# Two feed-forward layers around a gated three-branch attention mixer with norms

A Trainium2 kernel in Tile, and a series of changes to it. Each change is traced through the code, then its result is given.

`run` calls `ffn1`, `mixer` and `ffn2` in turn. The feed-forward layers form their products as seven block products per step, with fp32 operands split into a high and a low float32r part, and `evac` in `ffn_out` adds the PSUM results into `hT` or `hacc`. At the end of `ffn1` the sums of squares go through TensorE and `rsqrt`, which writes the row scales into `self.R`, while `ahead` starts the first mixer projections. `mixer` walks 12 attention units; while one runs, the projections of the next and a share of the gate columns fill in, and `self.R` scales every projection. Pools with tagged slots (among them `cp`, `up`, `mp`, and eight PSUM banks in `pp`) hold all tiles, and their slot waits and data dependencies order the engines.

## The inputs

The reference program's inputs, by name, type and shape:

~~~text
x: float32 [1, 1024, 1024]
meta_tokens: float32 [16, 1024]
t5_table: float32 [32, 12]
norm_ffn1: float32 [1, 1024]
w_ffn1_in: float32 [1, 1024, 5632]
w_ffn1_out: float32 [1, 2816, 1024]
norm_mix: float32 [1, 1024]
w_in: float32 [1, 1024, 3840]
lambda_q1: float32 [1, 64]
lambda_k1: float32 [1, 64]
lambda_q2: float32 [1, 64]
lambda_k2: float32 [1, 64]
subln_gain: float32 [1, 128]
natten_rpb: float32 [1, 8, 15, 31]
sink_logits: float32 [1, 8]
w_branch: float32 [1, 3, 512, 1024]
w_gate: float32 [1, 3, 1024, 1024]
w_out: float32 [1, 1024, 1024]
norm_ffn2: float32 [1, 1024]
w_ffn2_in: float32 [1, 1024, 5632]
w_ffn2_out: float32 [1, 2816, 1024]
final_norm: float32 [1024]
~~~

## The kernel

This version passes the check below. Parts that the changes do not touch are left out, as marked.

~~~python
import math
from contextlib import ExitStack
import concourse.bass as bass
import concourse.tile as tile
from concourse import mybir
from concourse.masks import make_identity
from concourse._compat import with_exitstack
F32 = mybir.dt.float32
F32R = mybir.dt.float32r
AF = mybir.ActivationFunctionType
ALU = mybir.AluOpType
P = 128
D = 1024
S = 1024
NM = 16
NT = S + NM
KT = D // P
DFF = 2816
NHT = DFF // P
EPS = 1e-6
BIG = 1e30
REL_A = 2064
REL_C = 512
REL_M = 160
NVEC = REL_A + REL_C + REL_M
WB = 128
W1 = NT // 4
W2 = S // 4
SLOT = (0, 1, 3, 4, 5, 6, 2)
class Trunk:
# ... lines 31 to 33 left out
    def setup(self):
        nc, tc, ctx, a = self.nc, self.tc, self.ctx, self.a
        self.cp = ctx.enter_context(tc.tile_pool(name="cp", bufs=1))
        self.pp = ctx.enter_context(tc.tile_pool(name="pp", bufs=1, space=bass.MemoryType.PSUM))
        self.dr = ctx.enter_context(tc.tile_pool(name="dr", bufs=1, space=bass.MemoryType.DRAM))
        cp = self.cp
        self.ident = cp.tile([P, P], F32, name="ident")
        make_identity(nc, self.ident)
        self.ones = cp.tile([P, P], F32, name="ones")
        nc.vector.memset(self.ones, 1.0)
        self.o1024 = cp.tile([P, 2], F32, name="o1024")
        nc.vector.memset(self.o1024, 1.0 / D)
        self.eps = cp.tile([P, 3], F32, name="eps")
        for i, n in enumerate((1, P, D)):
            nc.vector.memset(self.eps[:, i:i + 1], EPS * n)
        self.epsc = {n: self.eps[:, i:i + 1] for i, n in enumerate((1, P, D))}
        self.mhalf = cp.tile([P, 16], F32, name="mhalf")
        nc.vector.memset(self.mhalf, -0.5)
        self.zero16 = cp.tile([P, NM], F32, name="zero16")
        nc.vector.memset(self.zero16, 0.0)
        self.onec = cp.tile([P, NM], F32, name="onec")
        nc.vector.memset(self.onec, 1.0)
        self.R = cp.tile([P, NT], F32, name="R")
        self.gT = cp.tile([P, 25], F32, name="gT")
        self.g08 = cp.tile([P, 1], F32, name="g08")
        self.lamc = cp.tile([P, 2], F32, name="lamc")
        self.nsink = cp.tile([P, 8], F32, name="nsink")
        self.t15 = cp.tile([P, 8], F32, name="t15")
        self.h1d = self.dr.tile([KT, P, S], F32, name="h1d")
        self.h2t = self.dr.tile([8, P, D], F32, name="h2t")
        self.opd = self.dr.tile([3, 2, 7, P, 4 * W1], F32, name="opd")
        self.actd = self.dr.tile([NHT, P, S], F32, name="actd")
        self.optd = self.dr.tile([3, 2, 7, P, 1024], F32, name="optd")
        self.yd = self.dr.tile([12, P, S], F32, name="yd")
        self.gd = self.dr.tile([3 * KT, P, S], F32, name="gd")
        self.vecd = self.dr.tile([12, NVEC], F32, name="vecd")
        self.repA = self.dr.tile([P, 4 * REL_A], F32, name="repA")
        self.repC = self.dr.tile([P, 8 * (REL_C + REL_M)], F32, name="repC")
        self.rpbd = self.dr.tile([120, WB], F32, name="rpbd")
        self.repB = self.dr.tile([64, 120 * WB], F32, name="repB")
    BANKS = {"d": 1, "s": 3, "t": 3, "o": 1}
    DT = "stdstost"
    def ps(self, tag):
        return self.pp.tile([P, 512], F32, tag="ps_" + tag, name="ps_" + tag, bufs=self.BANKS[tag])
    def psd(self):
        tag = self.DT[self.rr % len(self.DT)]
        self.rr += 1
        return self.ps(tag)
    def copy_r(self, out, in_, scale=1.0):
        self.nc.scalar.activation(out, in_, AF.Copy, scale=scale)
    def sub(self, out, a, b):
        self.nc.vector.tensor_tensor(out=out, in0=a, in1=b, op=ALU.subtract)
    def sub_pool(self, out, a, b):
        self.nc.gpsimd.tensor_tensor(out=out, in0=a, in1=b, op=ALU.subtract)
    KORD = (0, 1, 2, 4, 5, 6, 3, 7)
    def wcols(self, w, col, sub=None, raw=None):
        nc, wp = self.nc, self.wp
        if raw is None:
            raw = wp.tile([P, D], F32, tag="wr", name="wr", bufs=1)
# ... lines 93 to 95 left out
    def wsplit(self, raw, sub=None):
        H, L = (self.up.tile([P, 512], F32R, tag=tag, name=tag, bufs=4) for tag in ("wH", "wL"))
# ... lines 98 to 101 left out
    def dense(self, ps, W, XH, XL, c0, n, nk=KT):
        mm = self.nc.tensor.matmul
        order = self.KORD if nk == KT else range(nk)
        for i, k in enumerate(order):
            H, L = W[k // 4]
# ... lines 107 to 110 left out
    pre = {}
    def ahead(self, W, col, chunks, tags):
        for (c0, n), tag in zip(chunks, tags):
            self.pre[col, c0] = ps = self.ps(tag)
            self.dense(ps, W, self.uh, self.ul, c0, n)
# ... lines 116 to 121 left out
    def wfirst(self, col):
        W = self.W0.pop(col, None)
        return self.wcols(self.w_in, col, self.sub_pool) if W is None else W
    def new_u(self):
        self.uh = [self.up.tile([P, NT], F32R, tag=f"uh{k}", name=f"uh{k}") for k in range(KT)]
        self.ul = [self.up.tile([P, NT], F32R, tag=f"ul{k}", name=f"ul{k}") for k in range(KT)]
    def split_u(self, k, h, gcol, c0, n):
        g = self.gT[:, gcol + k:gcol + k + 1]
        self.nc.scalar.activation(self.uh[k][:, c0:c0 + n], h, AF.Copy, scale=g)
        self.nc.vector.scalar_tensor_tensor(
            out=self.ul[k][:, c0:c0 + n], in0=h, scalar=g, in1=self.uh[k][:, c0:c0 + n].bitcast(F32),
            op0=ALU.mult, op1=ALU.subtract)
    def rstd_rows(self, r, blocks, pool):
        nc = self.nc
        i = 0
        while i < len(blocks):
            grp = [blocks[i]]
            while i + len(grp) < len(blocks) and len(grp) < 3 and blocks[i + len(grp)][2] == P and grp[0][2] == P:
                grp.append(blocks[i + len(grp)])
            n = grp[0][2]
            w = n * len(grp)
            dg = pool.tile([P, w], F32, tag="dg" if w <= P else "lt", name="dg", bufs=2 if w <= P else 1)
            for q, (b, c0, _) in enumerate(grp):
                nc.vector.tensor_scalar_mul(dg[:n, q * n:(q + 1) * n], self.ident[:n, :n], r[:n, b:b + 1])
            ps = self.psd()
            nc.tensor.matmul(ps[:, :w], self.ones[:n, :], dg[:n, :w], start=True, stop=True)
            c0 = grp[0][1]
            nc.scalar.copy(self.R[:, c0:c0 + w], ps[:, :w])
            i += len(grp)
    def stats_from_rows(self, ssum, pool, blocks, base):
        nc = self.nc
        ps = self.psd()
        for b, c0, n in blocks:
            nc.tensor.matmul(ps[:n, 2 * b:2 * b + 2], ssum[:, c0 - base:c0 - base + n], self.o1024,
                             start=True, stop=True)
        v = pool.tile([P, 16], F32, tag="stv", name="stv")
        r = pool.tile([P, 16], F32, tag="str", name="str")
        i = 0
        while i < len(blocks):
            b, n = blocks[i][0], blocks[i][2]
            k = 1
            while i + k < len(blocks) and blocks[i + k][2] == n:
                k += 1
            cs = slice(b, b + k)
            nc.vector.tensor_scalar_add(v[:n, cs], ps[:n, 2 * b:2 * b + 2 * k:2], EPS)
            nc.gpsimd.tensor_tensor(out=r[:n, cs], in0=v[:n, cs], in1=self.mhalf[:n, 0:k], op=ALU.pow)
            i += k
        self.rstd_rows(r, blocks, pool)
    def rsqrt(self, r, t, ps, n):
        nc = self.nc
        nc.scalar.activation(r, ps, AF.Ln, bias=self.epsc[1], scale=1.0 / n)
        nc.scalar.activation(r, r, AF.Exp, scale=-0.5)
        nc.scalar.activation(t, r, AF.Square)
        nc.vector.scalar_tensor_tensor(out=t, in0=ps, scalar=self.epsc[n], in1=t, op0=ALU.add, op1=ALU.mult)
        nc.vector.tensor_scalar(out=t, in0=t, scalar1=-0.5 / n, scalar2=1.5, op0=ALU.mult, op1=ALU.add)
        nc.vector.tensor_mul(r, r, t)
    def load_gains(self, pool):
        nc, a = self.nc, self.a
        cs = pool.tile([32, P], F32, tag="dg", name="cs", bufs=2)
        for i, n in enumerate(("norm_ffn1", "norm_mix", "norm_ffn2")):
            nc.scalar.dma_start(out=cs[8 * i:8 * i + 8], in_=a[n][0].rearrange("(k p) -> k p", p=P))
        nc.scalar.dma_start(out=cs[24:25], in_=a["subln_gain"])
        pg = self.psd()
        nc.tensor.transpose(pg[:, :25], cs[:25, :], self.ident[:25, :25])
        nc.vector.tensor_copy(self.gT, pg[:, :25])
        nc.vector.tensor_scalar_mul(self.g08, pg[:, 24:25], 1.0 - 0.2)
    def load_x(self, pool, hT, blocks):
        nc, a = self.nc, self.a
        for b, c0, n in blocks:
            p1, th, tl = self.slot_tags(pool, 1, 6 if b == 8 else b % 7)
            xt = p1.tile([P, D], F32, tag=tl, name="xt")
# ... lines 193 to 205 left out
            sq = p1.tile([P, D], F32, tag=th, name="sq0")
            st = pool.tile([P, 2], F32, tag="st", name="st", bufs=4)
# ... lines 208 to 212 left out
    BW = 384
    def bias_steps(self, pool):
        nc, a = self.nc, self.a
        def lam():
            lt = pool.tile([P, 4, 64], F32, tag="lt", name="lt")
            for i, n in enumerate(("lambda_q1", "lambda_k1", "lambda_q2", "lambda_k2")):
                nc.gpsimd.dma_start(out=lt[:, i, :], in_=a[n].broadcast_to([P, 64]))
            ls = pool.tile([P, 2], F32, tag="st", name="ls", bufs=4)
# ... lines 221 to 224 left out
            le = pool.tile([P, 2], F32, tag="st", name="le", bufs=4)
# ... lines 226 to 234 left out
        def vec(c0):
            def f():
                if not box:
                    box["tab"] = pool.tile([P, 12], F32, tag="tab", name="tab")
                    nc.vector.memset(box["tab"][32:64], -BIG)
                    nc.gpsimd.dma_start(out=box["tab"][0:32], in_=a["t5_table"])
                n = min(self.BW, NVEC - c0)
                oh = pool.tile([64, self.BW], F32, tag="lt", name="oh")
                nc.gpsimd.dma_start(out=oh[0:33, :n], in_=a["onehot"][:, c0:c0 + n])
                ps = self.ps("o")
                nc.tensor.matmul(ps[:12, :n], box["tab"][0:33, :], oh[0:33, :n], start=True, stop=True)
                v = pool.tile([12, self.BW], F32, tag="lt", name="v")
                nc.vector.tensor_scalar_mul(v[:, :n], ps[:12, :n], -1.0)
                nc.gpsimd.dma_start(out=self.vecd[:, c0:c0 + n], in_=v[:, :n])
# ... lines 249 to 257 left out
        def rpb():
            rt = pool.tile([120, WB], F32, tag="lt", name="rt")
# ... lines 260 to 275 left out
    def bslot(self, pool, b, i, w):
        pool, th, tl = self.slot_tags(pool, b, i)
        return (pool.tile([P, 4 * w], F32R, tag=th, name=f"bh{b}{i}"),
                pool.tile([P, 4 * w], F32R, tag=tl, name=f"bl{b}{i}"))
# ... lines 280 to 285 left out
    def build_b(self, pool, bt, w, blk, h, gcol, c0, tags):
        nc = self.nc
        n = 4 * w
        b11, b12, b21 = (pool.tile([P, n], F32, tag=tag, name="bu") for tag in tags)
        p5, th, tl = self.slot_tags(pool, blk, 5)
        b22, t1 = (p5.tile([P, n], F32, tag=tag, name="bu") for tag in (th, tl))
# ... lines 292 to 313 left out
    def split_b(self, HL, src):
        H, L = HL
        self.copy_r(H, src)
        self.sub(L, src, H.bitcast(F32))
    def load_b(self, pool, b, i, w, src, nk):
        H, L = self.bslot(pool, b, i, w)
# ... lines 320 to 325 left out
    def station(self, pool, srcs, nk=4):
        nc = self.nc
        n = nk * P
        ra = self.up.tile([P, D], F32, tag="wr", name="ra")
        rb = pool.tile([P, D], F32, tag="wr2", name="rb")
# ... lines 331 to 333 left out
        s1 = pool.tile([P, 512], F32, tag="s1", name="s1")[:, :n]
        s2 = pool.tile([P, 512], F32, tag="s2", name="s2")[:, :n]
        tt = nc.gpsimd.tensor_tensor
        def mats(i):
# ... lines 338 to 342 left out
            W = self.wsplit(src)
# ... lines 344 to 347 left out
    def products(self, mats, bts, w, nk, evac, after=None):
        mm = self.nc.tensor.matmul
        for i in range(7):
            H, L = mats(i)
# ... lines 352 to 362 left out
            if after is not None:
                after(i)
    def vadd(self, out, a, b, op=ALU.add):
        self.nc.vector.tensor_tensor(out=out, in0=a, in1=b, op=op)
    def ffn_in(self, pool, w_in, bt, w, second, emit, after):
        nc = self.nc
        units = [(0, (0,)), (1, (0,)), (0, (1,)), (1, (1,))] + [(j, (0, 1)) for j in range(2, NHT)]
        for x, (j, blks) in enumerate(units):
# ... lines 371 to 376 left out
            def evac(b, i, ps):
                if i == 0:
                    ev[b] = pool.tile([P, 4, w], F32, tag=f"e{b}", name="ev")
# ... lines 380 to 400 left out
    def ffn_out(self, bt, w, srcs, build, groups, scratch, cview, done):
        nks = (4, 4, 3)
        for c, nk in enumerate(nks):
            nxt = [[None] * 7, [None] * 7]
            for n in range(4):
                def after(i):
                    for b in range(2):
                        nxt[b][i] = build(c + 1, b, i, nks[c + 1])
                ev = {}
                def evac(b, i, ps):
                    c11, c12, c21, c22 = (cview(n, r, b, q) for r in range(2) for q in range(2))
                    if i == 0:
                        ev[b] = scratch(b)
                        self.vadd(c11, c11, ps)
                        self.nc.scalar.copy(ev[b][2], ps)
                        return
                    u4, u3, u2 = ev[b]
                    pool_add = self.vadd if c == 2 and n == 3 and i == 6 else self.nc.gpsimd.tensor_add
                    if i == 1:
                        self.vadd(c11, c11, ps)
                    elif i == 2:
                        self.vadd(u2, u2, ps)
                    elif i == 3:
                        self.vadd(u3, u2, ps)
                    elif i == 4:
                        self.vadd(u4, u2, ps)
                        self.vadd(c22, c22, ps)
                        pool_add(c22, c22, u3)
                    elif i == 5:
                        self.vadd(c21, c21, ps, ALU.subtract)
                        pool_add(c21, c21, u3)
                    else:
                        self.vadd(c12, c12, ps)
                        pool_add(c12, c12, u4)
                    if c == 2:
                        done(n, b, i)
                mats = self.station(self.pool, srcs(c, n, nk), nk)
                self.products(mats, groups(bt), w, nk, evac,
                              after if n == 3 and c < 2 else None)
            bt = nxt
    def ffn1(self, hT):
# ... lines 442 to 444 left out
        with tc.tile_pool(name="f1", bufs=1, reuse_waits="tile") as pool:
# ... lines 446 to 456 left out
            def emit(j, b, g, u):
                if j > 2 and b == 0 and side:
                    side.pop(0)()
                if j % 2 == 0:
                    acts[b] = pool.tile([P, 4, w], F32, tag=f"oA{b}", name="act")
# ... lines 462 to 467 left out
                t = pool.tile([P, 4, w], F32, tag=f"oT{b}", name="tsum")
# ... lines 469 to 483 left out
            ssum = pool.tile([P, NT], F32, tag="oA1", name="ssum")
            def square(m):
                if m == 0:
                    nc.scalar.activation(ssum, hT[:, m, :], AF.Square)
                    return
                sq = pool.tile([P, NT], F32, tag=f"oT{m // 4}", name="sq")
                nc.scalar.activation(sq, hT[:, m, :], AF.Square)
                (nc.vector if m % 4 == 3 else nc.gpsimd).tensor_add(ssum, ssum, sq)
            def done(n, b, i):
                if i == 6 and b and n < 3:
                    for m in (n, n + 4):
                        nc.sync.dma_start(out=self.h1d[m], in_=hT[:, m, NM:NT])
                        square(m)
            self.pool = pool
            tc.keep_in_program_order(nc.scalar.preload_act_table_set("natural_log_exp_and_others"))
            self.ffn_out(nxt, w, srcs, build, lambda bt: [(b, [bt[b]]) for b in range(2)],
                         lambda b: pool.tile([P, 3, w], F32, tag=f"e{b}", name="ev").rearrange("p q w -> q p w"),
                         lambda n, r, b, q: hT[:, n + 4 * r, (2 * b + q) * w:(2 * b + q + 1) * w], done)
            wv, wk = [self.wcols(self.w_in, c) for c in (1024, 512)]
            self.W0 = {1024: wv, 512: wk}
            self.new_u()
            for k in self.KORD[:6]:
                self.split_u(k, hT[:, k, :], 8, 0, NT)
            chunks = [(0, 272), (272, 512), (784, 256)]
            sums = [(self.ps("t"), c0, n) for c0, n in chunks]
            def add_up(t, first, last):
                for ps, c0, n in sums:
                    nc.tensor.matmul(ps[:, :n], self.ones, t[:, c0:c0 + n], start=first, stop=last)
            add_up(ssum, True, False)
            for k, tag in ((7, "oT1"), (3, "oT0")):
                for c0, n in ((0, 272), (272, NT - 272)):
                    self.split_u(k, hT[:, k, c0:c0 + n], 8, c0, n)
                    if c0 == 0:
                        sq = pool.tile([P, NT], F32, tag=tag, name="sq")
                        nc.scalar.activation(sq, hT[:, k, :], AF.Square)
                if k == 3:
                    self.ahead(wv, 1024, self.VCH[:1], "sss")
                add_up(sq, False, k == 3)
            for (ps, c0, n), tag in zip(sums, ("s1", "s2", "s1")):
                self.rsqrt(self.R[:, c0:c0 + n], pool.tile([P, 512], F32, tag=tag, name="rt")[:, :n], ps[:, :n], D)
            self.ahead(wv, 1024, self.VCH[1:], "ssso"[1:])
            self.ahead(wk, 512, self.VCH[:1], "d")
            for k in (3, 7):
                nc.sync.dma_start(out=self.h1d[k], in_=hT[:, k, NM:NT])
    QCH = [(NM, 512), (NM + 512, 512)]
    VCH = [(0, 272), (272, 256), (528, 256), (784, 256)]
    def q_steps(self, col, box):
        nc, mp = self.nc, self.mp
        def step(i, c0, n):
            def f():
                if i == 0:
                    box["W"] = self.wcols(self.w_in, col, self.sub_pool)
                    box["q"] = mp.tile([P, 2, S], F32R, tag="q", name="q", bufs=2)
                T = box["q"]
                ps = self.proj(box, col, c0, n)
                t = mp.tile([P, 512], F32, tag="t", name="t", bufs=2)
                nc.vector.scalar_tensor_tensor(out=t, in0=ps, scalar=-0.125, in1=self.R[:, c0:c0 + n],
                                               op0=ALU.mult, op1=ALU.mult)
                cs = slice(c0 - NM, c0 - NM + n)
                self.copy_r(T[0:64, 0, cs], t[0:64])
                self.copy_r(T[64:128, 1, cs], t[64:128])
                self.sub(T[64:128, 0, cs], t[0:64], T[0:64, 0, cs].bitcast(F32))
                self.sub(T[0:64, 1, cs], t[64:128], T[64:128, 1, cs].bitcast(F32))
            return f
        return [step(i, c0, n) for i, (c0, n) in enumerate(self.QCH)]
    def k_steps(self, col, box, kind):
        nc, mp = self.nc, self.mp
        width = 1136 if kind == "C" else NT
        def step(i, c0, n):
            def f():
                if i == 0:
                    box["W"] = self.wfirst(col)
                    box["kh"] = mp.tile([P, 2, width], F32R, tag="kh", name="kh", bufs=2)
                    if kind == "C":
                        box["kl"] = mp.tile([P, 2, width], F32R, tag="kh", name="kl", bufs=2)
                    else:
                        box["kl"] = mp.tile([P, width], F32R, tag="kl", name="kl", bufs=2)
                kh, kl = box["kh"], box["kl"]
                ps = self.proj(box, col, c0, n)
                t = mp.tile([P, 512], F32, tag="t", name="t", bufs=2)
# ... lines 564 to 596 left out
    def v_steps(self, col, box, kind):
# ... lines 598 to 613 left out
        def step(i, c0, n):
            def f():
                if i == 0:
                    box["W"] = self.wfirst(col)
                    box["v"] = mp.tile([P, 9, 2 * P], F32R, tag="v", name="v", bufs=2)
                    if kind == "B":
                        box["vs"] = mp.tile([P, 4, 2 * P], F32R, tag="vs", name="vs", bufs=2)
                        box["mv"] = mp.tile([P, NM], F32, tag="mv", name="mv", bufs=1)
                v = box["v"]
                ps = self.proj(box, col, c0, n)
                t = mp.tile([P, 512], F32, tag="t", name="t", bufs=2)
# ... lines 625 to 645 left out
                if i == 0:
                    pm = self.ps("t")
                    nc.tensor.transpose(pm[:NM, 0:P], t[:, 0:NM], self.ident)
                    split(v, pm, slice(8, 9), slice(0, NM), 1)
            return f
        return [step(i, c0, n) for i, (c0, n) in enumerate(self.VCH)]
    def gate_steps(self, br, n, box):
        nc, mp = self.nc, self.mp
        def step(i, c0, w):
            def f():
                if i == 0:
                    box["W"] = self.wcols(self.a["w_gate"][0, br], n * P, self.sub_pool)
                ps = self.dps()
                self.dense(ps, box["W"], self.uh, self.ul, c0, w)
                t = mp.tile([P, 512], F32, tag="t", name="t", bufs=2)
                nc.vector.tensor_mul(t, ps, self.R[:, c0:c0 + w])
                nc.sync.dma_start(out=self.gd[br * KT + n, :, c0 - NM:c0 - NM + w], in_=t)
            return f
        return [step(i, c0, w) for i, (c0, w) in enumerate(self.QCH)]
    def scores(self, ps, q, s, qs, kh, kl, ks, n, koff=0):
        mm = self.nc.tensor.matmul
        r = slice(64 * s, 64 * s + 64)
        mm(ps[:, :n], q[:, s, qs], kh[:, ks:ks + n], start=True, stop=False)
        mm(ps[:, :n], q[r, s, qs], kl[r, ks:ks + n], start=False, stop=True)
    def ttr(self, out, ps, bias, init, acc):
        self.nc.vector.tensor_tensor_reduce(out=out, in0=ps, in1=bias, scale=1.0, scalar=init, op0=ALU.add,
                                            op1=ALU.min, accum_out=acc)
    def cells(self, lst, rows, n):
        nc, mp = self.nc, self.mp
        pt = self.ps("t")
        for i, src in enumerate(lst):
            nc.tensor.transpose(pt[:rows, i * P:(i + 1) * P], src, self.ident)
        w = len(lst) * P
        pH = mp.tile([P, 512], F32R, tag="pH", name="pH", bufs=2)
        pL = mp.tile([P, 512], F32R, tag="pL", name="pL", bufs=2)
# ... lines 681 to 688 left out
    GATES = [3, 3, 2, 2, 1, 1, 0, 1, 3, 3, 4, 1]
    def unit_a(self, h):
# ... lines 691 to 696 left out
        def table(lo):
            def f():
                tb = mp.tile([P, 1600], F32, tag="tb", name="tb", bufs=2)
                nc.sync.dma_start(out=tb[:, :1424], in_=self.skew(
                    self.repA, P, 4 * REL_A, h * REL_A + 1040 + P * lo - 912, [[1, 1424]]))
                st["tb"], st["lo"] = tb, lo
            return f
        def smax(g, qi):
            def f():
                i = 2 * g + qi
                q, kh, kl = bq["q"], bk["kh"], bk["kl"]
                mx = mp.tile([P, 10], F32, tag="mx", name="mx", bufs=4)
                z = mx[:, 6:8]
                E = []
                for s in range(2):
                    e = mp.tile([P, NT], F32, tag="s", name="s", bufs=5)
                    for ci, (c0, n) in enumerate(((0, 348), (348, 348), (696, 344))):
                        ps = self.ps("s")
                        self.scores(ps, q, s, slice(i * P, (i + 1) * P), kh[:, s, :], kl, c0, n)
                        o = (7 - i - st["lo"]) * P + c0
                        m = 3 * s + ci
                        self.ttr(e[:, c0:c0 + n], ps[:, :n], st["tb"][:, o:o + n],
                                 3e38 if ci == 0 else mx[:, m - 1:m], mx[:, m:m + 1])
                    nc.scalar.activation(e, e, AF.Exp, bias=mx[:, 3 * s + 2:3 * s + 3], scale=-1.0,
                                         accum_out=z[:, s:s + 1])
                    E.append(e)
                c = mx[:, 8:10]
                nc.vector.reciprocal(c, z)
                nc.vector.tensor_mul(c, c, self.lamc)
                nc.scalar.mul(E[1], E[1], c[:, 1:2])
                nc.vector.scalar_tensor_tensor(out=E[0], in0=E[0], scalar=c[:, 0:1], in1=E[1],
                                               op0=ALU.mult, op1=ALU.add)
                st[qi] = E[0]
            return f
        def av(g, b):
            def f():
                v = bv["v"]
                if b == -1:
                    st["o"] = self.ps("o")
                    lst = [st[qi][:, 0:NM] for qi in range(2)]
                    rows = NM
                else:
                    lst = [st[qi][:, NM + (b + t) * P:NM + (b + t + 1) * P] for t in range(2) for qi in range(2)]
                    rows = P
                pH, pL = self.cells(lst, rows, len(lst))
                o = st["o"]
                def acc():
                    for t in range(len(lst) // 2):
                        kt = 8 if b == -1 else b + t
                        cs = slice(256 * t, 256 * t + 256)
                        first, last = b == -1, b == 6 and t == 1
                        mm = nc.tensor.matmul
                        mm(o[:, :256], v[:rows, kt, 0:P], pH[:rows, cs], start=first, stop=False)
                        mm(o[:, :256], v[:rows, kt, 0:P], pL[:rows, cs], start=False, stop=False)
                        mm(o[:, :256], v[:rows, kt, P:2 * P], pH[:rows, cs], start=False, stop=last)
                self.defer(acc)
            return f
        def norm(g):
            def f():
                self.defer(None)
                o = st["o"]
                sq = mp.tile([P, 256], F32, tag="sq", name="sq", bufs=2)
                nc.scalar.activation(sq, o[:, :256], AF.Square)
                pm = self.ps("t")
                nc.tensor.matmul(pm[:, :256], self.ones, sq, start=True, stop=True)
                r = mp.tile([P, 256], F32, tag="y", name="rs", bufs=2)
                self.rsqrt(r, mp.tile([P, 256], F32, tag="sq", name="t2", bufs=2), pm[:, :256], P)
                nc.vector.scalar_tensor_tensor(out=r, in0=o[:, :256], scalar=self.g08, in1=r,
                                               op0=ALU.mult, op1=ALU.mult)
                nc.sync.dma_start(out=self.yd[h, :, 256 * g:256 * g + 256], in_=r)
# ... lines 767 to 774 left out
    def unit_b(self, t):
# ... lines 776 to 783 left out
        def table(s):
            def f():
                h = 2 * t + s
                tb = mp.tile([P, 1600], F32, tag="tb", name="tb", bufs=2)
                f3 = tb[:, :1024].rearrange("p (r y) -> p r y", y=64)
                base = h * 15 * WB + 63
                nc.sync.dma_start(out=f3[0:64, 0:15, :], in_=self.skew(
                    self.repB, 64, 120 * WB, base, [[WB, 15], [1, 64]]))
                nc.sync.dma_start(out=f3[64:128, 1:16, :], in_=self.skew(
                    self.repB, 64, 120 * WB, base, [[WB, 15], [1, 64]]))
                nc.gpsimd.memset(f3[0:64, 15:16, :], BIG)
                nc.gpsimd.memset(f3[64:128, 0:1, :], BIG)
                nc.gpsimd.tensor_tensor(out=f3, in0=f3, in1=self.cmask[:, None, :].broadcast_to([P, 16, 64]),
                                        op=ALU.add)
                nc.gpsimd.tensor_copy(tb[:, 1024:1600], tb[:, 192:768])
                nc.gpsimd.memset(tb[0:64, 1024 + 512:1600], BIG)
                nc.gpsimd.memset(tb[64:128, 1024:1088], BIG)
                st["tb"] = tb
            return f
        def smax(s, rp):
            def f():
                q, kh, kl = bq["q"], bk["kh"], bk["kl"]
                tb = st["tb"]
                if 2 <= rp <= 5:
                    sb = rp - 2
                    p0, nl = pos(sb), 512 - P * sb
                    segs = [(0, nl, 0, tb[:, 1024:1024 + nl]), (nl, NM, 576, self.zero16),
                            (nl + NM, 576 - nl, nl, tb[:, 1024 + nl:1600])]
                    width, cut = 592, (256, 384, 256, 336)[sb]
                elif rp < 2:
                    L = 7 - 2 * rp
                    p0, width, cut = 0, 528, 264
                    segs = [(0, 512, 0, tb[:, L * 64:L * 64 + 512]), (512, NM, 512, self.zero16)]
                else:
                    L = 15 - 2 * rp
                    p0, width, cut = 512, 528, 264
                    segs = [(0, NM, 512, self.zero16), (NM, 512, 0, tb[:, L * 64:L * 64 + 512])]
                e = mp.tile([P, NT], F32, tag="s", name="s", bufs=5)
                mx = mp.tile([P, 10], F32, tag="mx", name="mx", bufs=4)
                z = mx[:, 6:8]
                np_ = 0
                for b0, b1 in ((0, cut), (cut, width)):
                    ps = self.ps("s")
                    self.scores(ps, q, s, slice(rp * P, (rp + 1) * P), kh[:, s, :], kl, p0 + b0, b1 - b0)
                    for so, sn, dst, bias in segs:
                        lo, hi = max(so, b0), min(so + sn, b1)
                        if lo >= hi:
                            continue
                        self.ttr(e[:, dst + lo - so:dst + hi - so], ps[:, lo - b0:hi - b0],
                                 bias[:, lo - so:hi - so], 3e38 if np_ == 0 else mx[:, np_ - 1:np_],
                                 mx[:, np_:np_ + 1])
                        np_ += 1
                nc.scalar.activation(e[:, :width], e[:, :width], AF.Exp, bias=mx[:, np_ - 1:np_], scale=-1.0,
                                     accum_out=z[:, 0:1])
                nc.vector.reciprocal(z[:, 1:2], z[:, 0:1])
                nc.scalar.mul(e[:, :width], e[:, :width], z[:, 1:2])
                st[rp % 2] = e
            return f
        def av(s, g, part):
            def f():
                mm = nc.tensor.matmul
                v, vs = bv["v"], bv["vs"]
                vc = slice(P * s, P * s + P)
# ... lines 847 to 886 left out
        def fin(s, g):
            def f():
                o = st["o"]
                r, x = slice(64 * s, 64 * s + 64), slice(64 - 64 * s, 128 - 64 * s)
                tmp = mp.tile([P, 256], F32, tag="sq", name="tmp", bufs=2)
                nc.scalar.copy(tmp[r], o[x, :256])
                y = mp.tile([P, 256], F32, tag="y", name="y", bufs=2)
                nc.vector.tensor_add(y[r], o[r, :256], tmp[r])
                nc.sync.dma_start(out=self.yd[4 + t, r, 256 * g:256 * g + 256], in_=y[r])
            return f
# ... lines 897 to 903 left out
    def unit_c(self, t, shared):
# ... lines 905 to 915 left out
        def table():
            tb0 = mp.tile([P, 1600], F32, tag="tb", name="tb", bufs=2)
            tb = tb0[:, :1376].rearrange("p (h c) -> p h c", c=688)
            for i in range(2):
                h = 2 * t + i
                b = h * w
                for d0, n, off in ((0, P, b + 128), (144, P, b + 256), (288, P, b + 384),
                                   (416, P, b + 256), (544, NM, b + REL_C + 144), (560, P, b + 384)):
                    nc.sync.dma_start(out=tb[:, i, d0:d0 + n], in_=self.skew(self.repC, P, 8 * w, off, [[1, n]]))
                nc.gpsimd.tensor_scalar_mul(tb[:, i, P:P + NM], self.onec, self.t15[:, h:h + 1])
                nc.gpsimd.memset(tb[:, i, 272:288], BIG)
            st["tb"] = tb
        def smax(j):
            def f():
                q, kh, kl, tb = bq["q"], bk["kh"], bk["kl"], st["tb"]
                k0, n = (0, 272) if j == 0 else (144 * (j - 1), 272 if j == 7 else 416)
                tc0 = 416 if j == 0 else 0
                e = mp.tile([P, NT], F32, tag="s", name="s", bufs=5)
                e = e[:, :832].rearrange("p (h c) -> p h c", c=416)
                mx = mp.tile([P, 10], F32, tag="mx", name="mx", bufs=4)
                z = mx[:, 6:8]
                for i in range(2):
                    h = 2 * t + i
                    ps = self.ps("s")
                    self.scores(ps, q, i, slice(j * P, (j + 1) * P), kh[:, g, :], kl[:, g, :], k0, n)
                    self.ttr(e[:, i, :n], ps[:, :n], tb[:, i, tc0:tc0 + n], self.nsink[:, h:h + 1], mx[:, i:i + 1])
                    nc.scalar.activation(e[:, i, :n], e[:, i, :n], AF.Exp, bias=mx[:, i:i + 1], scale=-1.0,
                                         accum_out=z[:, i:i + 1])
                nc.vector.tensor_tensor(out=mx[:, 2:4], in0=mx[:, 0:2], in1=self.nsink[:, 2 * t:2 * t + 2],
                                        op=ALU.subtract)
                nc.scalar.activation(mx[:, 4:6], mx[:, 2:4], AF.Exp)
                nc.vector.tensor_add(z, z, mx[:, 4:6])
                nc.vector.reciprocal(z, z)
                for i in range(2):
                    nc.scalar.mul(e[:, i, :n], e[:, i, :n], z[:, i:i + 1])
                st["e"] = e
            return f
        def av(j):
            def f():
                mm = nc.tensor.matmul
                e, v = st["e"], bv["v"]
                vc = slice(P * g, P * g + P)
                o = self.ps("o")
                blocks = [(b, 144 * (b - max(j - 1, 0))) for b in range(max(j - 1, 0), min(j + 1, 7) + 1)]
                groups = [blocks[0:2], blocks[2:3]] if len(blocks) == 3 else [blocks]
                first = True
                for grp in groups:
                    pH, pL = self.cells([e[:, i, c:c + P] for _, c in grp for i in range(2)], P, 0)
                    for x, (b, _) in enumerate(grp):
                        cs = slice(256 * x, 256 * x + 256)
                        mm(o[:, :256], v[:, b, vc], pH[:, cs], start=first, stop=False)
                        mm(o[:, :256], v[:, b, vc], pL[:, cs], start=False, stop=False)
                        first = False
                pH, pL = self.cells([e[:, i, P:P + NM] for i in range(2)], NM, 0)
                mm(o[:, :256], v[:NM, 8, vc], pH[:NM, :256], start=False, stop=False)
                mm(o[:, :256], v[:NM, 8, vc], pL[:NM, :256], start=False, stop=True)
                tmp = mp.tile([P, 256], F32, tag="sq", name="tmp", bufs=2)
                nc.scalar.copy(tmp[0:64], o[64:128, :256])
                if j % 2 == 0:
                    st["y"] = mp.tile([P, 256], F32, tag="y", name="y", bufs=2)
                y = st["y"]
                ys = slice(P * (j % 2), P * (j % 2) + P)
                nc.vector.tensor_add(y[0:64, ys], o[0:64, 0:128], tmp[0:64, 0:128])
                nc.vector.tensor_add(y[64:128, ys], o[0:64, 128:256], tmp[0:64, 128:256])
                if j % 2:
                    nc.sync.dma_start(out=self.yd[8 + t, :, P * (j - 1):P * (j + 1)], in_=y)
            return f
        steps.append(table)
        for j in range(8):
            steps += [smax(j), av(j)]
        return proj, steps
    def mixer(self):
        nc, a, tc = self.nc, self.a, self.tc
        with tc.tile_pool(name="mp", bufs=1, reuse_waits="tile") as mp:
            self.mp = mp
            self.cmask = mp.tile([P, 64], F32, tag="cm", name="cmask")
            nc.sync.dma_start(out=self.cmask, in_=a["colmask"])
            shared = ({}, {})
# ... lines 994 to 1000 left out
            gi = 0
            for i, (_, steps) in enumerate(units):
                fill = list(units[i + 1][0]) if i + 1 < len(units) else []
                for _ in range(self.GATES[i]):
                    fill += gates[gi]
                    gi += 1
# ... lines 1007 to 1022 left out
    def wbranch(self, br, n):
        nc = self.nc
        raw = self.wp.tile([P, 512], F32, tag="wr", name="wr", bufs=1)
# ... lines 1026 to 1028 left out
    def branch0_steps(self):
# ... lines 1030 to 1032 left out
        def step(n, ci):
            def f():
                if n == 0 and ci == 0:
                    box["H"] = [up.tile([P, NT], F32R, tag=f"uh{i}", name=f"yh{i}") for i in range(4)]
                    box["L"] = [up.tile([P, NT], F32R, tag=f"uh{i + 4}", name=f"yl{i}") for i in range(4)]
                    for i in range(4):
                        self.load_y(i, box["H"][i], box["L"][i])
                if ci == 0:
                    box["W"] = self.wbranch(0, n)
                    if n < 7:
                        self.mg.append(up.tile([P, S], F32, tag=f"ul{n}", name=f"mg{n}"))
                    else:
                        self.mg.append(self.mp.tile([P, S], F32, tag="s", name=f"mg{n}", bufs=5))
                ps = self.ps("dt"[ci])
                self.dense(ps, box["W"], box["H"], box["L"], 512 * ci, 512, nk=4)
                self.nc.scalar.copy(self.mg[n][:, 512 * ci:512 * ci + 512], ps)
            return f
        return [step(n, ci) for n in range(KT) for ci in range(2)]
    def branch1_load(self):
        mp = self.mp
        H = [mp.tile([P, NT], F32R, tag="kl", name="yh1", bufs=2) for _ in range(2)]
        H += [mp.tile([P, S], F32R, tag="vs", name="yh1", bufs=2) for _ in range(2)]
        q = mp.tile([P, 2, S], F32R, tag="q", name="yl1", bufs=2)
        v = mp.tile([P, 2, 9 * P], F32R, tag="v", name="yl1", bufs=2)
        L = [q[:, 0, :], q[:, 1, :], v[:, 0, :], v[:, 1, :]]
# ... lines 1058 to 1060 left out
    def branch2_load(self):
        mp = self.mp
        k = [mp.tile([P, 2, 1136], F32R, tag="kh", name="yh2", bufs=2) for _ in range(2)]
        q = mp.tile([P, 2, S], F32R, tag="q", name="yl2", bufs=2)
        v = mp.tile([P, 2, 9 * P], F32R, tag="v", name="yl2", bufs=2)
        H = [k[i // 2][:, i % 2, :] for i in range(4)]
        L = [q[:, 0, :], q[:, 1, :], v[:, 0, :], v[:, 1, :]]
# ... lines 1068 to 1070 left out
    def merge(self):
# ... lines 1072 to 1074 left out
        def gate(br, n):
            gt = mp.tile([P, S], F32, tag="s", name="gt", bufs=5)
# ... lines 1077 to 1079 left out
        for br in (1, 2):
            yH, yL = self.y1 if br == 1 else self.branch2_load()
            for n in range(KT):
# ... lines 1083 to 1086 left out
                W = self.W1 if br == 1 and n == 0 else self.wbranch(br, n)
# ... lines 1088 to 1093 left out
        self.uh = [self.up.tile([P, NT], F32R, tag=f"uh{n}", name=f"uh{n}") for n in range(KT)]
        self.ul = []
        for n in range(KT):
            self.ul.append(self.up.tile([P, NT], F32R, tag=f"ul{(n + 7) % 8}", name=f"ul{n}"))
# ... lines 1098 to 1102 left out
    def out_proj(self, pool, hp, hT):
# ... lines 1104 to 1106 left out
        for ci in range(2):
            cs = slice(512 * ci, 512 * ci + 512)
            prev, ssum = ssum, (hp if ci else pool).tile([P, 512], F32, tag="ssum" if ci else "bh06", name="ssum")
            for n in range(KT):
                W = self.wcols(a["w_out"][0], n * P, raw=pool.tile([P, D], F32, tag="wr2", name="rb") if n % 2 else None)
                res = pool.tile([P, 512], F32, tag=("oA1", "e1")[n % 2], name="res")
# ... lines 1113 to 1118 left out
                else:
                    sq = pool.tile([P, 512], F32, tag="oT1", name="sq")
# ... lines 1121 to 1124 left out
        return ssum
    def token_half(self, pool, hT, ssum, ci):
        nc = self.nc
        self.stats_from_rows(ssum, pool, [(b, NM + 512 * ci + P * b, P) for b in range(4)], NM + 512 * ci)
    def token_major(self, pool, hT, n, ci, tag):
        nc = self.nc
        tt = pool.tile([P, 4, P], F32, tag=tag, name="tt")
# ... lines 1132 to 1136 left out
    def ffn2(self, hp):
# ... lines 1138 to 1140 left out
        with tc.tile_pool(name="f2", bufs=1, reuse_waits="tile") as pool:
            hT = hp.tile([P, KT, S], F32, tag="h", name="h2T")
# ... lines 1143 to 1152 left out
            def emit(j, b, g, u):
                if j > 2 and b == 0 and side:
                    self.token_major(pool, hT, *side.pop(0), "oA1")
                o = acts[b] = pool.tile([P, 512], F32, tag="oA0", name="act")
# ... lines 1157 to 1159 left out
                if j % 2 == 0:
                    wos[b] = pool.tile([P, 4, w], F32, tag=("oT0", "oT1")[b], name="wo")
# ... lines 1162 to 1164 left out
                else:
                    t = pool.tile([P, 4, w], F32, tag="oA1", name="wt")
# ... lines 1167 to 1180 left out
            hacc = hp.tile([P, 8, D], F32, tag="h", name="hacc")
            for i in range(8):
                nc.sync.dma_start(out=hacc[:, i, :], in_=self.h2t[i])
            fn = pool.tile([P, D], F32, tag="oA0", name="fn")
# ... lines 1185 to 1189 left out
            def done(n, b, i):
# ... lines 1191 to 1195 left out
                if first:
                    fst[m] = pool.tile([P, 4], F32, tag="fst", name="fst", bufs=4)
                st = fst[m]
                sq = pool.tile([P, 512], F32, tag="oT1", name="fsq")
# ... lines 1200 to 1213 left out
            self.ffn_out(nxt, 512, srcs, build, lambda bt: [(0, bt)],
                         lambda b: [pool.tile([P, 512], F32, tag=t, name="ev") for t in ("e0", "e1", "oT0")],
                         lambda n, r, b, q: hacc[:, n + 4 * r, 512 * q:512 * q + 512], done)
    def run(self):
# ... lines 1218 to 1220 left out
        self.up = self.wp = self.ctx.enter_context(tc.tile_pool(name="up", bufs=1, reuse_waits="tile"))
        with tc.tile_pool(name="h1", bufs=1, side="right", reuse_waits="tile") as hp:
            self.ffn1(hp.tile([P, KT, NT], F32, tag="h", name="hT"))
        self.mixer()
        hp = self.ctx.enter_context(tc.tile_pool(name="h2", bufs=1, side="right", reuse_waits="tile"))
        self.ffn2(hp)
_INS = ['x', 'meta_tokens', 't5_table', 'norm_ffn1', 'w_ffn1_in', 'w_ffn1_out', 'norm_mix', 'w_in', 'lambda_q1',
        'lambda_k1', 'lambda_q2', 'lambda_k2', 'subln_gain', 'natten_rpb', 'sink_logits', 'w_branch', 'w_gate',
        'w_out', 'norm_ffn2', 'w_ffn2_in', 'w_ffn2_out', 'final_norm']
_OUTS = [((1, 1024, 1024), 'float32')]
@with_exitstack
def trunk_kernel(ctx: ExitStack, tc: tile.TileContext, args: dict):
    Trunk(ctx, tc, args).run()
# ... lines 1234 to 1255 left out
def kernel(**inputs):
# ... lines 1257 to 1265 left out
    for name, val in host.items():
        a = _np.ascontiguousarray(val)
        arrays[f"in_{name}_dram"] = a
        args[name] = nc.dram_tensor(f"in_{name}_dram", a.shape, _mybir.dt.from_np(a.dtype),
                                    kind="ExternalInput").ap()
    for i, (shape, dtype) in enumerate(_OUTS):
        dt = _mybir.dt.from_np(_np.dtype(dtype))
        args["out"] = nc.dram_tensor(f"out_{i}_dram", shape, dt, kind="ExternalOutput").ap()
# ... lines 1274 to 1278 left out
~~~

## The check

Each version is built for the chip and then run in the instruction-level simulator with its race detector on. The run must end, and the outputs must be finite and agree with the reference within bounds. A version can fail by a data race (a PSUM bank conflict among them), a semaphore race, a deadlock, NaN or inf, wrong values, a read of memory that it has not written, or a refusal by the build. The simulator fills memory that was never written with NaN and refuses most reads of bytes that still belong to an earlier tile. Tile gives a tile its slot at its first write; tiles of one tag take their slots in the order in which the code first writes them, while other ready work may be reordered; a deadlock over slots is found when the kernel is built.

## Change 1, to the kernel above

~~~diff
--- before.py
+++ after.py
@@ -43,10 +43,12 @@
         nc.vector.memset(self.ones, 1.0)
         self.o1024 = cp.tile([P, 2], F32, name="o1024")
         nc.vector.memset(self.o1024, 1.0 / D)
-        self.eps = cp.tile([P, 3], F32, name="eps")
-        for i, n in enumerate((1, P, D)):
-            nc.vector.memset(self.eps[:, i:i + 1], EPS * n)
-        self.epsc = {n: self.eps[:, i:i + 1] for i, n in enumerate((1, P, D))}
+        self.epsc = cp.tile([P, 1], F32, name="epsc")
+        nc.vector.memset(self.epsc, EPS)
+        self.epsp = {}
+        for n in (P, D):
+            self.epsp[n] = cp.tile([P, 1], F32, name="epsp")
+            nc.vector.memset(self.epsp[n], EPS * n)
         self.mhalf = cp.tile([P, 16], F32, name="mhalf")
         nc.vector.memset(self.mhalf, -0.5)
         self.zero16 = cp.tile([P, NM], F32, name="zero16")
@@ -169,10 +171,10 @@
         self.rstd_rows(r, blocks, pool)
     def rsqrt(self, r, t, ps, n):
         nc = self.nc
-        nc.scalar.activation(r, ps, AF.Ln, bias=self.epsc[1], scale=1.0 / n)
+        nc.scalar.activation(r, ps, AF.Ln, bias=self.epsc, scale=1.0 / n)
         nc.scalar.activation(r, r, AF.Exp, scale=-0.5)
         nc.scalar.activation(t, r, AF.Square)
-        nc.vector.scalar_tensor_tensor(out=t, in0=ps, scalar=self.epsc[n], in1=t, op0=ALU.add, op1=ALU.mult)
+        nc.vector.scalar_tensor_tensor(out=t, in0=ps, scalar=self.epsp[n], in1=t, op0=ALU.add, op1=ALU.mult)
         nc.vector.tensor_scalar(out=t, in0=t, scalar1=-0.5 / n, scalar2=1.5, op0=ALU.mult, op1=ALU.add)
         nc.vector.tensor_mul(r, r, t)
     def load_gains(self, pool):
@@ -990,6 +992,7 @@
             self.mp = mp
             self.cmask = mp.tile([P, 64], F32, tag="cm", name="cmask")
             nc.sync.dma_start(out=self.cmask, in_=a["colmask"])
+            tc.keep_in_program_order(nc.scalar.preload_act_table_set("natural_log_exp_and_others"))
             shared = ({}, {})
             units = [self.unit_a(h) for h in range(4)] + [self.unit_b(t) for t in range(4)] + \
                     [self.unit_c(t, shared) for t in range(4)]
~~~

The change replaces the three-column `eps` tile with an `epsc` tile and two tiles named `epsp`, made in a loop, and adds a preload of the activation table set at the start of `mixer`. Two things are to be checked: whether `epsp[P]` and `epsp[D]` each hold a slot in `cp` until their last read in `rsqrt`, and whether every activation around the added preload runs with its function's table set active.

`epsp[P]` and `epsp[D]` both carry `name="epsp"` with no `tag=` and no `bufs=` in `cp`, which has `bufs=1`. A tile without a tag goes by its name, so the two share one slot. The loop memsets `epsp[P]` first, and that tile takes the slot. Its reader is `rsqrt` with `n` equal to `P`, called from `norm` in `unit_a`. The memset of `epsp[D]` is that tile's first write, so it waits for those reads.

In `ffn1`, `rsqrt(self.R[:, c0:c0 + n], ..., D)` reads `epsp[D]` and then writes `self.R`. `q_steps` multiplies by `self.R`, `smax` scores with the resulting `q`, `av` accumulates `o` from those scores, and `norm` squares `o` before its `rsqrt` reads `epsp[P]`. Thus `epsp[D]` waits for `epsp[P]`, whose last read waits for `self.R`, which waits for `epsp[D]`, with 1 slot of 1 taken.

The added preload names the set that `ffn1` already preloads and touches no tile, so it neither harms the activations nor opens the circle. The build cannot place the second memset.

Verdict: it deadlocks.

Result: the version deadlocked.

~~~text
DeadlockException: Deadlock detected!
Tile epsp_76 (needed by I-77, InstMemset from kernel.py::51) is waiting for a slot of tag 'epsp' (without tag= or offset=, a tile's tag is its name) of pool 'cp' (bufs=1); all of that tag's slots are held by epsp_74.
Tile rt_9335 (needed by I-9338, InstActivation from kernel.py::176) is waiting for a slot of tag 's1' of pool 'f1' (bufs=1); all of that tag's slots are held by rt_9321.
Tile ps_s_9493 (needed by I-9494, InstMatmult from kernel.py::110) is waiting for a slot of tag 'ps_s' (without tag= or offset=, a tile's tag is its name) of pool 'pp' (bufs=3); all of that tag's slots are held by ps_s_9293, ps_s_9342, ps_s_9367.
[cut]
~~~

## Change 2, to the kernel above

~~~diff
--- before.py
+++ after.py
@@ -43,10 +43,12 @@
         nc.vector.memset(self.ones, 1.0)
         self.o1024 = cp.tile([P, 2], F32, name="o1024")
         nc.vector.memset(self.o1024, 1.0 / D)
-        self.eps = cp.tile([P, 3], F32, name="eps")
-        for i, n in enumerate((1, P, D)):
-            nc.vector.memset(self.eps[:, i:i + 1], EPS * n)
-        self.epsc = {n: self.eps[:, i:i + 1] for i, n in enumerate((1, P, D))}
+        self.epsc = cp.tile([P, 1], F32, name="epsc")
+        nc.vector.memset(self.epsc, EPS)
+        self.epsp = {}
+        for n in (P, D):
+            self.epsp[n] = cp.tile([P, 1], F32, name="epsp")
+            nc.vector.memset(self.epsp[n], EPS * n)
         self.mhalf = cp.tile([P, 16], F32, name="mhalf")
         nc.vector.memset(self.mhalf, -0.5)
         self.zero16 = cp.tile([P, NM], F32, name="zero16")
@@ -169,10 +171,10 @@
         self.rstd_rows(r, blocks, pool)
     def rsqrt(self, r, t, ps, n):
         nc = self.nc
-        nc.scalar.activation(r, ps, AF.Ln, bias=self.epsc[1], scale=1.0 / n)
+        nc.scalar.activation(r, ps, AF.Ln, bias=self.epsc, scale=1.0 / n)
         nc.scalar.activation(r, r, AF.Exp, scale=-0.5)
         nc.scalar.activation(t, r, AF.Square)
-        nc.vector.scalar_tensor_tensor(out=t, in0=ps, scalar=self.epsc[n], in1=t, op0=ALU.add, op1=ALU.mult)
+        nc.vector.scalar_tensor_tensor(out=t, in0=ps, scalar=self.epsp[n], in1=t, op0=ALU.add, op1=ALU.mult)
         nc.vector.tensor_scalar(out=t, in0=t, scalar1=-0.5 / n, scalar2=1.5, op0=ALU.mult, op1=ALU.add)
         nc.vector.tensor_mul(r, r, t)
     def load_gains(self, pool):
@@ -495,7 +497,6 @@
                         nc.sync.dma_start(out=self.h1d[m], in_=hT[:, m, NM:NT])
                         square(m)
             self.pool = pool
-            tc.keep_in_program_order(nc.scalar.preload_act_table_set("natural_log_exp_and_others"))
             self.ffn_out(nxt, w, srcs, build, lambda bt: [(b, [bt[b]]) for b in range(2)],
                          lambda b: pool.tile([P, 3, w], F32, tag=f"e{b}", name="ev").rearrange("p q w -> q p w"),
                          lambda n, r, b, q: hT[:, n + 4 * r, (2 * b + q) * w:(2 * b + q + 1) * w], done)
@@ -990,6 +991,7 @@
             self.mp = mp
             self.cmask = mp.tile([P, 64], F32, tag="cm", name="cmask")
             nc.sync.dma_start(out=self.cmask, in_=a["colmask"])
+            tc.keep_in_program_order(nc.scalar.preload_act_table_set("natural_log_exp_and_others"))
             shared = ({}, {})
             units = [self.unit_a(h) for h in range(4)] + [self.unit_b(t) for t in range(4)] + \
                     [self.unit_c(t, shared) for t in range(4)]
~~~

The change replaces the `eps` tile with `epsc` and two tiles named `epsp`, and moves the table-set preload from before `ffn_out` in `ffn1` to the start of `mixer`. Two things are to be checked: whether the activations in `ffn1`'s `square` and `rsqrt` run with their functions' table set active, and whether `epsp[P]` and `epsp[D]` each hold a slot in `cp` until their last read.

`square` runs `Square`, and `rsqrt` runs `Ln`, `Exp` and `Square`, now with no preload ahead of them in `ffn1`. The Trainium skill's page "ScalarE: Activation LUTs" says that a back-end pass places a load before each activation that needs one, so moving the preload leaves every activation with its function's table set active. It has no tile operand, and this place holds.

Two tiles named `epsp` come from `cp`, a pool with `bufs=1`, with no tag of their own; their shared name gives them 1 slot. `n = P` comes first in `for n in (P, D)`, so `epsp[P]` owns the slot until its last read. That read is the `scalar_tensor_tensor` of `rsqrt` called with `P` by `norm` in `unit_a`, on data from `o`.

`o` comes from `av`, that from the scores of `smax`, and those from `q`, which `q_steps` scales by `self.R`. `self.R` is written by the three `rsqrt` calls with `D` in `ffn1`, and these read `epsp[D]`. The memset of `epsp[D]` needs the slot that `epsp[P]` holds, so the circle is closed and the schedule stops.

Verdict: it deadlocks.

Result: the version deadlocked.

~~~text
DeadlockException: Deadlock detected!
Tile epsp_76 (needed by I-77, InstMemset from kernel.py::51) is waiting for a slot of tag 'epsp' (without tag= or offset=, a tile's tag is its name) of pool 'cp' (bufs=1); all of that tag's slots are held by epsp_74.
Tile rt_9334 (needed by I-9337, InstActivation from kernel.py::176) is waiting for a slot of tag 's1' of pool 'f1' (bufs=1); all of that tag's slots are held by rt_9320.
Tile ps_s_9492 (needed by I-9493, InstMatmult from kernel.py::110) is waiting for a slot of tag 'ps_s' (without tag= or offset=, a tile's tag is its name) of pool 'pp' (bufs=3); all of that tag's slots are held by ps_s_9292, ps_s_9341, ps_s_9366.
[cut]
~~~

## Change 3, to the kernel above

~~~diff
--- before.py
+++ after.py
@@ -517,11 +517,11 @@
                         sq = pool.tile([P, NT], F32, tag=tag, name="sq")
                         nc.scalar.activation(sq, hT[:, k, :], AF.Square)
                 if k == 3:
-                    self.ahead(wv, 1024, self.VCH[:1], "sss")
+                    self.ahead(wv, 1024, self.VCH[:1], "s")
                 add_up(sq, False, k == 3)
             for (ps, c0, n), tag in zip(sums, ("s1", "s2", "s1")):
                 self.rsqrt(self.R[:, c0:c0 + n], pool.tile([P, 512], F32, tag=tag, name="rt")[:, :n], ps[:, :n], D)
-            self.ahead(wv, 1024, self.VCH[1:], "ssso"[1:])
+            self.ahead(wv, 1024, self.VCH[1:], "sso")
             self.ahead(wk, 512, self.VCH[:1], "d")
             for k in (3, 7):
                 nc.sync.dma_start(out=self.h1d[k], in_=hT[:, k, NM:NT])
@@ -662,11 +662,13 @@
                 nc.sync.dma_start(out=self.gd[br * KT + n, :, c0 - NM:c0 - NM + w], in_=t)
             return f
         return [step(i, c0, w) for i, (c0, w) in enumerate(self.QCH)]
-    def scores(self, ps, q, s, qs, kh, kl, ks, n, koff=0):
+    def scores(self, lst, q, qs, ks, n):
         mm = self.nc.tensor.matmul
-        r = slice(64 * s, 64 * s + 64)
-        mm(ps[:, :n], q[:, s, qs], kh[:, ks:ks + n], start=True, stop=False)
-        mm(ps[:, :n], q[r, s, qs], kl[r, ks:ks + n], start=False, stop=True)
+        for ps, s, kh, kl in lst:
+            mm(ps[:, :n], q[:, s, qs], kh[:, ks:ks + n], start=True, stop=False)
+        for ps, s, kh, kl in lst:
+            r = slice(64 * s, 64 * s + 64)
+            mm(ps[:, :n], q[r, s, qs], kl[r, ks:ks + n], start=False, stop=True)
     def ttr(self, out, ps, bias, init, acc):
         self.nc.vector.tensor_tensor_reduce(out=out, in0=ps, in1=bias, scale=1.0, scalar=init, op0=ALU.add,
                                             op1=ALU.min, accum_out=acc)
@@ -686,7 +688,7 @@
         f, self.pend = self.pend, f
         if f:
             f()
-    GATES = [3, 3, 2, 2, 1, 1, 0, 1, 3, 3, 4, 1]
+    GATES = [2, 2, 2, 2, 1, 1, 0, 0, 4, 5, 4, 1]
     def unit_a(self, h):
         nc, mp = self.nc, self.mp
         box = {"q": None}
@@ -707,19 +709,18 @@
                 q, kh, kl = bq["q"], bk["kh"], bk["kl"]
                 mx = mp.tile([P, 10], F32, tag="mx", name="mx", bufs=4)
                 z = mx[:, 6:8]
-                E = []
-                for s in range(2):
-                    e = mp.tile([P, NT], F32, tag="s", name="s", bufs=5)
-                    for ci, (c0, n) in enumerate(((0, 348), (348, 348), (696, 344))):
-                        ps = self.ps("s")
-                        self.scores(ps, q, s, slice(i * P, (i + 1) * P), kh[:, s, :], kl, c0, n)
-                        o = (7 - i - st["lo"]) * P + c0
+                E = [mp.tile([P, NT], F32, tag="s", name="s", bufs=5) for _ in range(2)]
+                for ci, (c0, n) in enumerate(((0, 348), (348, 348), (696, 344))):
+                    lst = [(self.ps("s"), s, kh[:, s, :], kl) for s in range(2)]
+                    self.scores(lst, q, slice(i * P, (i + 1) * P), c0, n)
+                    o = (7 - i - st["lo"]) * P + c0
+                    for ps, s, _, _ in lst:
                         m = 3 * s + ci
-                        self.ttr(e[:, c0:c0 + n], ps[:, :n], st["tb"][:, o:o + n],
+                        self.ttr(E[s][:, c0:c0 + n], ps[:, :n], st["tb"][:, o:o + n],
                                  3e38 if ci == 0 else mx[:, m - 1:m], mx[:, m:m + 1])
+                for s, e in enumerate(E):
                     nc.scalar.activation(e, e, AF.Exp, bias=mx[:, 3 * s + 2:3 * s + 3], scale=-1.0,
                                          accum_out=z[:, s:s + 1])
-                    E.append(e)
                 c = mx[:, 8:10]
                 nc.vector.reciprocal(c, z)
                 nc.vector.tensor_mul(c, c, self.lamc)
@@ -824,7 +825,7 @@
                 np_ = 0
                 for b0, b1 in ((0, cut), (cut, width)):
                     ps = self.ps("s")
-                    self.scores(ps, q, s, slice(rp * P, (rp + 1) * P), kh[:, s, :], kl, p0 + b0, b1 - b0)
+                    self.scores([(ps, s, kh[:, s, :], kl)], q, slice(rp * P, (rp + 1) * P), p0 + b0, b1 - b0)
                     for so, sn, dst, bias in segs:
                         lo, hi = max(so, b0), min(so + sn, b1)
                         if lo >= hi:
@@ -935,9 +936,9 @@
                 mx = mp.tile([P, 10], F32, tag="mx", name="mx", bufs=4)
                 z = mx[:, 6:8]
                 for i in range(2):
+                    ps = self.ps("s")
+                    self.scores([(ps, i, kh[:, g, :], kl[:, g, :])], q, slice(j * P, (j + 1) * P), k0, n)
                     h = 2 * t + i
-                    ps = self.ps("s")
-                    self.scores(ps, q, i, slice(j * P, (j + 1) * P), kh[:, g, :], kl[:, g, :], k0, n)
                     self.ttr(e[:, i, :n], ps[:, :n], tb[:, i, tc0:tc0 + n], self.nsink[:, h:h + 1], mx[:, i:i + 1])
                     nc.scalar.activation(e[:, i, :n], e[:, i, :n], AF.Exp, bias=mx[:, i:i + 1], scale=-1.0,
                                          accum_out=z[:, i:i + 1])
~~~

The change makes `scores` take a list and issue all `kh` matmuls before the `kl` ones, pairs both `s` values per chunk in `unit_a`, and redistributes `GATES`. Two things are to be checked: whether the paired `ps_s` and `E` tiles get slots in first-write order with each accumulation intact, and whether every gate step still reads `self.uh` and `self.ul` before `branch0_steps` reuses their slots.

Each `ci` in `unit_a` now makes two `ps_s` tiles of `[P, 512]` F32, one 2 KiB bank each, against 3 slots. `scores` writes both `kh` products, then both `kl` products. The Trainium skill's page "PSUM — Partial Sum Buffer" says a starting matmul clears written-bits only in its own bank, so the second `start=True` leaves the first sum standing. Within the loop a later tile waits for the `ttr` of an earlier chunk, and the four matmuls of that chunk stand earlier in the code. `E[0]` and `E[1]` are first written by consecutive `ttr` calls in that order; with `st[0]` they are 3 tiles in 5 slots. The minima use columns 0 to 2 and 3 to 5. `"s"` and `"sso"` give the `ahead` chunks the same tags.

Both `GATES` lists sum to 24, three branches times eight columns, so `gi` visits each gate once. Both give 19 gates to units 0 to 9, 4 to unit 10 and 1 to unit 11. The moved gates stay within units 0 to 9, and gates 19 to 23 keep their units. The last `dense` reads of `self.uh` and `self.ul` therefore keep their place before `branch0_steps`.

Verdict: it passes the check.

Result: the version passed the check.

## Change 4, to the kernel above

~~~diff
--- before.py
+++ after.py
@@ -43,10 +43,12 @@
         nc.vector.memset(self.ones, 1.0)
         self.o1024 = cp.tile([P, 2], F32, name="o1024")
         nc.vector.memset(self.o1024, 1.0 / D)
-        self.eps = cp.tile([P, 3], F32, name="eps")
-        for i, n in enumerate((1, P, D)):
-            nc.vector.memset(self.eps[:, i:i + 1], EPS * n)
-        self.epsc = {n: self.eps[:, i:i + 1] for i, n in enumerate((1, P, D))}
+        self.epsc = cp.tile([P, 1], F32, name="epsc")
+        nc.vector.memset(self.epsc, EPS)
+        self.epsp = {}
+        for n in (P, D):
+            self.epsp[n] = cp.tile([P, 1], F32, name="epsp")
+            nc.vector.memset(self.epsp[n], EPS * n)
         self.mhalf = cp.tile([P, 16], F32, name="mhalf")
         nc.vector.memset(self.mhalf, -0.5)
         self.zero16 = cp.tile([P, NM], F32, name="zero16")
@@ -169,10 +171,10 @@
         self.rstd_rows(r, blocks, pool)
     def rsqrt(self, r, t, ps, n):
         nc = self.nc
-        nc.scalar.activation(r, ps, AF.Ln, bias=self.epsc[1], scale=1.0 / n)
+        nc.scalar.activation(r, ps, AF.Ln, bias=self.epsc, scale=1.0 / n)
         nc.scalar.activation(r, r, AF.Exp, scale=-0.5)
         nc.scalar.activation(t, r, AF.Square)
-        nc.vector.scalar_tensor_tensor(out=t, in0=ps, scalar=self.epsc[n], in1=t, op0=ALU.add, op1=ALU.mult)
+        nc.vector.scalar_tensor_tensor(out=t, in0=ps, scalar=self.epsp[n], in1=t, op0=ALU.add, op1=ALU.mult)
         nc.vector.tensor_scalar(out=t, in0=t, scalar1=-0.5 / n, scalar2=1.5, op0=ALU.mult, op1=ALU.add)
         nc.vector.tensor_mul(r, r, t)
     def load_gains(self, pool):
@@ -517,11 +519,11 @@
                         sq = pool.tile([P, NT], F32, tag=tag, name="sq")
                         nc.scalar.activation(sq, hT[:, k, :], AF.Square)
                 if k == 3:
-                    self.ahead(wv, 1024, self.VCH[:1], "sss")
+                    self.ahead(wv, 1024, self.VCH[:2], "sss")
                 add_up(sq, False, k == 3)
             for (ps, c0, n), tag in zip(sums, ("s1", "s2", "s1")):
                 self.rsqrt(self.R[:, c0:c0 + n], pool.tile([P, 512], F32, tag=tag, name="rt")[:, :n], ps[:, :n], D)
-            self.ahead(wv, 1024, self.VCH[1:], "ssso"[1:])
+            self.ahead(wv, 1024, self.VCH[2:], "ssso"[2:])
             self.ahead(wk, 512, self.VCH[:1], "d")
             for k in (3, 7):
                 nc.sync.dma_start(out=self.h1d[k], in_=hT[:, k, NM:NT])
~~~

The change replaces the `eps` tile with `epsc` and two tiles named `epsp`, and moves the second `VCH` chunk of `wv` into the earlier `ahead` call. Two things are to be checked: whether the two `ahead` calls give each `VCH` chunk one PSUM slot after its `uh` and `ul` are written, and whether `epsp[P]` and `epsp[D]` each hold a slot in `cp` until their last read.

`self.VCH[:2]` zipped with `"sss"` gives (0, 272) and (272, 256) tag `s`; `self.VCH[2:]` with `"so"` gives (528, 256) `s` and (784, 256) `o`. That is three tiles for the 3 `ps_s` slots and one for `ps_o`, while `sums` holds the `t` slots. The early call stands after both `split_u` pieces of `k == 3`, columns 0 to 271 and 272 to 1039, and the other seven `k` are split before it. Each chunk reads written data.

`cp` has `bufs=1`, and both `epsp` tiles take their tag from the one name, so there is 1 slot for two tiles. The loop memsets `epsp[P]` first. It keeps the slot until `norm` in `unit_a` has called `rsqrt` with `P`.

The memset of `epsp[D]` waits for that. The `rsqrt` calls with `D` in `ffn1` wait for `epsp[D]`, and `self.R` waits for them. `q_steps` reads `self.R`, `smax` needs that `q`, `av` needs the scores, and `norm` needs `o` from `av`. The read that would free the slot lies behind the memset that wants it.

Verdict: it deadlocks.

Result: the version deadlocked.

~~~text
DeadlockException: Deadlock detected!
Tile epsp_76 (needed by I-77, InstMemset from kernel.py::51) is waiting for a slot of tag 'epsp' (without tag= or offset=, a tile's tag is its name) of pool 'cp' (bufs=1); all of that tag's slots are held by epsp_74.
Tile rt_9360 (needed by I-9363, InstActivation from kernel.py::176) is waiting for a slot of tag 's1' of pool 'f1' (bufs=1); all of that tag's slots are held by rt_9346.
Tile ps_s_9492 (needed by I-9493, InstMatmult from kernel.py::110) is waiting for a slot of tag 'ps_s' (without tag= or offset=, a tile's tag is its name) of pool 'pp' (bufs=3); all of that tag's slots are held by ps_s_9293, ps_s_9318, ps_s_9367.
[cut]
~~~
